# A change to a kernel

A Trainium2 kernel in raw Bass. Each change is traced through the code before it is run; then its result is given, and at the end why.

## The inputs

From the reference program:

~~~python
D_MODEL = 1024
BATCH = 1
SEQ = 256
DEPTH = 2
DEC_BATCH = 8
DEC_SEQ = 8
PAST_LEN = 2048
PAGE_SIZE = 128
BRANCH_WIDTH = D_MODEL // 2
N_BRANCH = 3
LRU_WIDTH = BRANCH_WIDTH
LRU_BLOCKS = 8
LRU_BLOCK = LRU_WIDTH // LRU_BLOCKS
CONV_WIDTH = 4
LRU_C = 8.0
MLA_HEADS = 8
QK_NOPE = 64
QK_ROPE = 32
QK_HEAD = QK_NOPE + QK_ROPE
V_HEAD = BRANCH_WIDTH // MLA_HEADS
Q_LORA = D_MODEL // 4
KV_LORA = D_MODEL // 4
ROPE_THETA = 10000.0
Q_BLOCK = 128
ATTN_SCALE = QK_HEAD ** -0.5
CHUNK = 128
SGU_WIDTH = BRANCH_WIDTH
SGU_GROUPS = 4
SGU_GROUP_DIM = SGU_WIDTH // SGU_GROUPS
D_FF = ((8 * D_MODEL + 3 * 256 - 1) // (3 * 256)) * 256
EPS = 1e-6
NEG_INF = -1e30
OFF_CQ = LRU_WIDTH
OFF_CKV = OFF_CQ + Q_LORA
OFF_KPE = OFF_CKV + KV_LORA
OFF_U = OFF_KPE + QK_ROPE
OFF_V = OFF_U + SGU_WIDTH
OFF_G = OFF_V + SGU_WIDTH
IN_WIDTH = OFF_G + N_BRANCH * D_MODEL
kernel_name = 'hybrid_rglru_mla_chunkmlp_decode_step'
~~~

The reference program's inputs, by name, type and shape:

~~~text
x_prompt: float32 [1, 256, 1024]
x_sample: float32 [8, 8, 1024]
cache_kv_latent: float32 [2, 160, 128, 256]
cache_k_rope: float32 [2, 160, 128, 32]
page_table: int32 [8, 16]
state_rglru_h: float32 [2, 8, 512]
state_rglru_conv: float32 [2, 8, 3, 512]
attn_norm: float32 [2, 1024]
w_in: float32 [2, 1024, 5152]
conv_w: float32 [2, 4, 512]
conv_b: float32 [2, 512]
lru_gate_a_w: float32 [2, 8, 64, 64]
lru_gate_a_b: float32 [2, 8, 64]
lru_gate_x_w: float32 [2, 8, 64, 64]
lru_gate_x_b: float32 [2, 8, 64]
lru_lambda: float32 [2, 512]
q_a_norm: float32 [2, 256]
w_uq: float32 [2, 256, 768]
kv_a_norm: float32 [2, 256]
w_ukv: float32 [2, 256, 1024]
q_nope_norm: float32 [2, 64]
q_rope_norm: float32 [2, 32]
k_nope_norm: float32 [2, 64]
k_rope_norm: float32 [2, 32]
sgu_ln_g: float32 [2, 512]
sgu_ln_b: float32 [2, 512]
sgu_w: float32 [2, 4, 128, 128]
sgu_b: float32 [2, 4, 128]
w_branch: float32 [2, 3, 512, 1024]
w_out: float32 [2, 1024, 1024]
ffn_norm: float32 [2, 1024]
w_gate: float32 [2, 1024, 2816]
w_up: float32 [2, 1024, 2816]
w_down: float32 [2, 2816, 1024]
~~~

## The kernel

This version passes the check below. Parts that the changes do not touch are left out, as marked.

~~~python
from contextlib import ExitStack
import numpy as np
import concourse.bass as bass
from concourse import mybir
DEPTH, D, SEQ, NB, NT = 2, 1024, 256, 8, 8
TS = NB * NT
T = SEQ + TS
KT = D // 128
H, DN, DR, DV = 8, 64, 32, 64
HT = H * NT
KVL = 256
PAGE, NPG, PAST, NPHYS = 128, 16, 2048, 160
NF = 2816 // 128
UNIT = 1024
SLOTS = 3
N_A, N_D, N_E, N_F, N_G = 19, 36, 8, 2 * NF, NF
UNITS = N_A + N_D + N_E + N_F + N_G
U_D, U_E, U_F, U_G = N_A, N_A + N_D, N_A + N_D + N_E, N_A + N_D + N_E + N_F
assert UNITS % SLOTS == 0
EPS = 1e-6
SCALE = float((DN + DR) ** -0.5)
# ... lines 22 to 27 stand in the diff
        at[name] = (n, n + width)
        n += width
    return at, n
VEC, NVEC = _columns((("attn_g", 8), ("ffn_g", 8), ("conv_w", 16), ("conv_b", 4), ("ba", 4), ("bx", 4),
                      ("lam", 4), ("qa_g", 2), ("kva_g", 2), ("qn_g", 1), ("kn_g", 1), ("qr_g", 1),
                      ("kr_g", 1), ("ln_g", 4), ("ln_b", 4), ("h0", 4 * NB), ("conv0", 4 * NB * 3)))
CONST, NCONST = _columns((("ident", 128), ("blk64", 128), ("blk32", 128), ("rot", 128), ("sel", 512),
                          ("cos", T), ("sin", T), ("mask", 384)))
BANK_USES = [36, 36, 36, 35, 14, 18, 15, 7]
def build_program(nc, ins, outs):
# ... lines 38 to 40 left out
    def sb(name, shape, dt=f32, on=None):
        return (on or ctx).enter_context(nc.sbuf_tensor(name, shape, dt))
    x = sb("x", [128, KT, T])
    h_hi, h_lo = sb("h_hi", [128, KT, T], f32r), sb("h_lo", [128, KT, T], f32r)
    raw = sb("raw", [128, SLOTS, UNIT])
# ... lines 46 to 53 left out
    table = sb("table", [1, NB * NPG], i32)
# ... lines 55 to 65 left out
    st1.close()
    y1_hi, y1_lo = sb("y1_hi", [128, 4, T], f32r), sb("y1_lo", [128, 4, T], f32r)
    st = ExitStack()
    comb_hi = sb("comb_hi", [128, 2, 2, 320], f32r, on=st)
    comb_lo = sb("comb_lo", [128, 2, 2, 320], f32r, on=st)
    qabs = sb("qabs", [128, 2, NB, HT], on=st)
# ... lines 72 to 81 stand in the diff
    qn = sb("qn", [128, 4, T], on=st2)
    qpe = sb("qpe", [128, 2, T], on=st2)
    st3 = ExitStack()
    tmp8 = sb("tmp8", [128, KT, T], on=st3)
    cq = sb("cq", [128, 2, T], on=st3)
    cq_hi, cq_lo = sb("cq_hi", [128, 2, T], f32r, on=st3), sb("cq_lo", [128, 2, T], f32r, on=st3)
    ge = sb("ge", [128, 4, T], on=st3)
    wgate = sb("wgate", [128, 2, 4, 128], on=st3)
    wsp = sb("wsp", [128, 4, 128], on=st3)
    wss = sb("wss", [TS, 4, TS], on=st3)
    sbias = sb("sbias", [128, 4, T], on=st3)
# ... lines 93 to 111 stand in the diff
    sraw = sb("sraw", [128, 2, NPG, 128], on=st4)
    prob = sb("prob", [128, NPG, HT], on=st4)
    kss = sb("kss", [128, 2, NPG, H], on=st4)
    m1 = sb("m1", [128, HT], on=st4)
    snp = sb("snp", [TS, HT], on=st4)
    mx = sb("mx", [HT, 1 + HT + 2], on=st4)
    page = [sb(f"page{i}", [128, NPG, PGW], on=st4) for i in (1, 0)][::-1]
    st4.close()
    st.close()
    st5 = ExitStack()
# ... lines 122 to 131 left out
    PS = ctx.enter_context(nc.psum_tensor("PS", [128, 8, 512], f32))
    eps_t = small[:, 47:48]
    def cst(name):
        return const[:, CONST[name][0]:CONST[name][1]]
    def v(name, i=0, n=1):
        return vec[:, VEC[name][0] + i:VEC[name][0] + i + n]
    def f(t):
        return t.bitcast(f32)
# ... lines 140 to 142 left out
    waits_passed = ctx.enter_context(nc.semaphore("waits_passed"))
    class Signal:
        def __init__(self, name, per_layer, credit=0):
            self.sem = ctx.enter_context(nc.semaphore(name))
            self.per_layer, self.credit = per_layer, credit
        def at(self, l, n):
            return l * self.per_layer + (n + self.credit)
    loaded = Signal("inputs_loaded", 0)
# ... lines 151 to 154 left out
    raw_in = [Signal(f"weights_loaded{s}", 16 * UNITS // SLOTS) for s in range(SLOTS)]
    hi_done = Signal("weights_hi", UNITS)
    lo_done = Signal("weights_lo", UNITS)
    unit_done = Signal("unit_done", UNITS, credit=SLOTS)
# ... lines 159 to 233 left out
    ps_mm = Signal("prompt_scores", H)
    ps_max = Signal("prompt_max", H)
    ps_exp = Signal("prompt_exp", H)
    ps_prob = Signal("prompt_prob", H)
    ps_tr = Signal("prompt_prob_transposed", H)
    ps_pT = Signal("prompt_probT", H)
# ... lines 240 to 246 stand in the diff
    pt_mm = Signal("page_transposed", NPG * NB)
    pt_hi = Signal("page_hi", NPG * NB)
    pt_lo = Signal("page_lo", NPG * NB)
    pk_mm = Signal("page_keys", NPG * NB)
    pk_sq = Signal("page_squared", NPG * NB)
    pk_s = Signal("page_scores_copied", NPG * NB)
    pk_r = Signal("page_rotary_copied", NPG * NB)
    pk_ss = Signal("page_norms", NPG * NB)
    s_rs = Signal("seq_rs", NB)
    s_used = Signal("seq_scores_used", NB)
    s_m1 = Signal("seq_page_max", NB)
    s_m1T = Signal("seq_max_transposed", NB)
# ... lines 259 to 262 left out
    s_pv = Signal("seq_pv", NB)
# ... lines 264 to 279 left out
    out_sent = Signal("outputs_sent", 16 * 5)
    y_sent = Signal("y_sent", 0)
    def unit_at(c, i=0, step=0):
        return i * step + c, c % SLOTS, i * (step // SLOTS) + c // SLOTS
# ... lines 284 to 291 stand in the diff
        def last(self, l, b):
            n = self.base[b] + self.inside[b]
            return bank_free[b].at(l, n if self.i is None else self.i * self.step[b] + n)
        def take(self, l, b):
# ... lines 296 to 310 left out
    @block.sync
    def _(sp):
        sp.dma_start(x[:], ins["xT"]).then_inc(loaded.sem, 16)
        sp.dma_start(const[:], ins["consts"]).then_inc(loaded.sem, 16)
# ... lines 315 to 325 stand in the diff
        sp.wait_ge(out_sent.sem, DEPTH * out_sent.per_layer)
    @block.gpsimd
# ... lines 328 to 339 stand in the diff
            pool.dma_start(vec[:], ins["vecs"][bass.ds(l, 1)].rearrange("o p n -> p (o n)")).then_inc(vec_in.sem, 16)
            pool.wait_ge(unit_done.sem, unit_done.at(l, 0))
            pool.sem_inc(waits_passed, 1)
            for t_, n_ in ((wgate, "wgate"), (wsp, "wsp"), (wss, "wss"), (sbias, "sbias")):
                src = ins[n_][bass.ds(l, 1)]
# ... lines 345 to 348 left out
            pool.sem_inc(waits_passed, 1)
            nc.gpsimd.affine_select(out=wsp[:], in_=wsp[:], compare_op=ALU.is_ge, fill=0.0, base=0,
                                    pattern=[[0, 4], [1, 128]], channel_multiplier=-1)
            nc.gpsimd.affine_select(out=wss[:], in_=wss[:], compare_op=ALU.is_ge, fill=0.0, base=0,
                                             pattern=[[0, 4], [1, TS]], channel_multiplier=-1).then_inc(sgu_w.sem, 1)
            pool.wait_ge(kpe_ready.sem, kpe_ready.at(l, 1))
            pool.sem_inc(waits_passed, 1)
            pool.wait_ge(cscaled.sem, cscaled.at(l, 2))
            pool.sem_inc(waits_passed, 1)
            pool.dma_start(outs["lat"][bass.ds(l, 1)].rearrange("o p k t -> p (o k) t"), lat[:]).then_inc(out_sent.sem, 16)
            pool.dma_start(outs["kpe"][bass.ds(l, 1)].rearrange("o p t -> p (o t)"), kpe[0:DR, :]).then_inc(out_sent.sem, 16)
            for n, src in ((0, va), (1, ua)):
                pool.wait_ge(gsq.sem, gsq.at(l, n + 1))
                pool.sem_inc(waits_passed, 1)
# ... lines 363 to 365 left out
                if n == 0:
                    pool.wait_ge(lru_h.sem, lru_h.at(l, 1))
                    pool.sem_inc(waits_passed, 1)
                    pool.dma_start(outs["hlast"][bass.ds(l, 1)].rearrange("o p k t -> p (o k) t"), hlast[:]).then_inc(out_sent.sem, 16)
                    pool.dma_start(outs["convn"][bass.ds(l, 1)].rearrange("o p k b t -> p (o k) b t"), convn[:]).then_inc(out_sent.sem, 16)
            pool.wait_ge(vln.sem, vln.at(l, 1))
            pool.sem_inc(waits_passed, 1)
            pool.dma_start(outs["vrows"][bass.ds(l, 1)].rearrange("o p k t -> p (o k) t"), va[:, :, SEQ:T]).then_inc(out_sent.sem, 16)
            pool.wait_ge(y2_ready.sem, y2_ready.at(l, 1))
            pool.sem_inc(waits_passed, 1)
            pool.wait_ge(y0_ready.sem, y0_ready.at(l, 1))
            pool.sem_inc(waits_passed, 1)
            pool.wait_ge(qpe_ready.sem, qpe_ready.at(l, 1))
            pool.sem_inc(waits_passed, 1)
            pool.wait_ge(out_sent.sem, out_sent.at(l, 80))
            pool.sem_inc(waits_passed, 1)
# ... lines 382 to 394 left out
            pool.sem_inc(waits_passed, 1)
            pat = [[8, NB], [0, H], [1, NT]]
# ... lines 397 to 399 left out
            nc.gpsimd.affine_select(out=snew[:], in_=snew[:], compare_op=ALU.is_ge, fill=MASKED, base=0,
                                                pattern=[[-8, NB], [0, H], [0, NT]], channel_multiplier=1).then_inc(sn_ready.sem, 1)
            pool.wait_ge(abs_ready.sem, abs_ready.at(l, 1))
            pool.sem_inc(waits_passed, 1)
            pool.wait_ge(wk_ready.sem, wk_ready.at(l, 1))
            pool.sem_inc(waits_passed, 1)
            pool.wait_ge(y1p.sem, y1p.at(l, 4))
# ... lines 407 to 415 stand in the diff
                q0 = 0 if par else 288
                for k in range(2):
                    src = qabs[:, k, bass.ds(b, 1), :].rearrange("p o (g c) -> p (o g) c", g=2)
                    nc.gpsimd.tensor_copy(comb_hi[:, k, :, q0:q0 + 32], src)
                pool.drain()
                for k in range(2):
                    src = qabs[:, k, bass.ds(b, 1), :].rearrange("p o (g c) -> p (o g) c", g=2)
# ... lines 423 to 431 stand in the diff
                    s = c % 2
                    src = page[par][:, 4 * c:4 * c + 4, 0:DR].rearrange("p a (o c) -> p a o c", o=1).to_broadcast([128, 4, 2, DR])
                    dst = rope4[:, s].rearrange("p a (o c) -> p a o c", o=4)
# ... lines 435 to 451 stand in the diff
        pe.sem_inc(unit_done.sem, SLOTS)
        for b in range(8):
            pe.sem_inc(bank_free[b].sem, 1)
        pe.wait_ge(loaded.sem, 48)
        pe.wait_ge(consts_set.sem, 2)
        def tiles(out, slot, pairs, first=True, last=True):
            for n, (t, a_hi, a_lo) in enumerate(pairs):
                c = slice(128 * t, 128 * t + 128)
                for m, (w, a) in enumerate(((w_hi, a_hi), (w_hi, a_lo), (w_lo, a_hi))):
                    done = mm(out, w[:, slot, c], a, start=first and n == 0 and m == 0,
                              stop=last and n == len(pairs) - 1 and m == 2)
            return done
        def full_unit(l, u, slot, bank):
            pe.wait_ge(lo_done.sem, lo_done.at(l, u + 1))
            pe.wait_ge(bank_free[bank].sem, banks.take(l, bank))
            tiles(PS[:, bank, 0:T], slot, [(k, h_hi[:, k, :], h_lo[:, k, :]) for k in range(KT)]).then_inc(unit_done.sem, 1)
# ... lines 468 to 477 left out
        def project(l):
# ... lines 479 to 491 left out
            mm(PS[:, 7, 0:T], cst("blk32"), tmp8[:, 4, :], start=True, stop=True).then_inc(cstat.sem, 1)
# ... lines 493 to 496 left out
            mm(PS[:, 4, 0:T], cst("rot"), kpe[:], start=True, stop=True).then_inc(krot_mm.sem, 1)
# ... lines 498 to 500 left out
            for j in range(4):
                pe.wait_ge(conv_done.sem, conv_done.at(l, j + 1))
                for g in range(2):
                    b = 4 + (2 * j + g) % 4
                    pe.wait_ge(bank_free[b].sem, banks.take(l, b))
                    mm(PS[:, b, 0:T], wgate[:, g, j, :], xc[:, j, :], start=True, stop=True).then_inc(lgate_mm.sem, 1)
            pe.wait_ge(clo.sem, clo.at(l, 1))
            for u, ms in ((13, ((0, 1), (1, 2), (2, 3), (3, 0))), (14, ((0, 1), (1, 2)))):
                pe.wait_ge(lo_done.sem, lo_done.at(l, u + 1))
                for m, b in ms:
                    pe.wait_ge(bank_free[b].sem, banks.take(l, b))
                    last = tiles(PS[:, b, 0:T], u % SLOTS, [(2 * m + k, cq_hi[:, k, :], cq_lo[:, k, :]) for k in range(2)])
                    last.then_inc((unit_done if m == len(ms) - 1 else uq_mm).sem, 1)
# ... lines 514 to 534 left out
            for j in range(2):
                pe.wait_ge(bank_free[4 + j].sem, banks.take(l, 4 + j))
                mm(PS[:, 4 + j, 0:T], cst("rot"), qpe[:, j, :], start=True, stop=True).then_inc(qrot_mm.sem, 1)
            pe.wait_ge(vln.sem, vln.at(l, 1))
            for c, b in ((0, 7), (1, 6), (2, 3)):
                n = 128 if c < 2 else TS
                pe.wait_ge(bank_free[b].sem, banks.take(l, b))
                pe.sem_inc(waits_passed, 1)
                for g in range(4):
                    last = nc.tensor.transpose(PS[0:n, b, 128 * g:128 * g + 128], va[:, g, 128 * c:128 * c + n], cst("ident"))
                last.then_inc(vT_mm.sem, 1)
            pe.wait_ge(sgu_w.sem, sgu_w.at(l, 1))
            for g in range(4):
# ... lines 548 to 552 left out
                mm(PS[:, g, SEQ:T], vt(2)[0:TS, 128 * g:128 * g + 128], wss[:, g, :], start=True, stop=True).then_inc(sgu_mm.sem, 1)
        def prepare_attention(l):
# ... lines 555 to 584 left out
            pe.sem_inc(waits_passed, 1)
            for k in range(2):
                last = nc.tensor.transpose(PS[0:TS, 3, 128 * k:128 * k + 128], lat[:, k, SEQ:T], cst("ident"))
# ... lines 588 to 600 left out
        def prompt_attention(l):
# ... lines 602 to 610 left out
            for h in range(H):
# ... lines 612 to 616 left out
                for i in range(3):
                    last = nc.tensor.transpose(PS[:, b, 128 * i:128 * i + 128], sp_[:, h % 2, 128 * i:128 * i + 128], cst("ident"))
                last.then_inc(ps_tr.sem, 1)
                ob = 4 + (h // 2) % 2
                if h % 2 == 0:
                    pe.wait_ge(bank_free[ob].sem, banks.take(l, ob))
                pe.wait_ge(vp_ready.sem, vp_ready.at(l, 2))
                pe.wait_ge(ps_pT.sem, ps_pT.at(l, h + 1))
                o = PS[64 * (h % 2):64 * (h % 2) + 64, ob, :]
# ... lines 626 to 655 stand in the diff
        def seq_max(l, b, par):
            pe.wait_ge(s_m1.sem, s_m1.at(l, b + 1))
            pe.sem_inc(waits_passed, 1)
            nc.tensor.transpose(PS[0:HT, 6 + par, 260:388], m1[:], cst("ident")).then_inc(s_m1T.sem, 1)
        def seq_spread(l, b, par):
            pe.wait_ge(s_diag.sem, s_diag.at(l, b + 1))
            pe.sem_inc(waits_passed, 1)
            mm(PS[:, 6 + par, 388:388 + HT], ones[0:HT, :], mx[:, 1:1 + HT], start=True, stop=True).then_inc(s_mb.sem, 1)
        def seq_values(l, b, par):
            pe.wait_ge(s_exp.sem, s_exp.at(l, b + 1))
            pe.sem_inc(waits_passed, 1)
            o = PS[0:HT, 6 + par, 0:KVL + 2]
            for p in range(NPG):
                mm(o, prob[:, p, :], page[par][:, p, DR:PGW], start=p == 0, stop=False)
            mm(o, snew_of(b), latnew[:], start=False, stop=True).then_inc(s_pv.sem, 1)
        def snew_of(b):
            return snp[:]
        def seq_transpose(l, b, par):
            pe.wait_ge(s_o.sem, s_o.at(l, b + 1))
            pe.sem_inc(waits_passed, 1)
            for k in range(2):
# ... lines 677 to 697 stand in the diff
                pe.wait_ge(bank_free[b].sem, banks.last(l, b))
# ... lines 699 to 709 stand in the diff
            seq_values(l, b, 1)
            seq_transpose(l, b, 1)
            pe.wait_ge(s_done.sem, s_done.at(l, NB))
            pe.wait_ge(pk_s.sem, pk_s.at(l, NB * NPG))
            for j in range(4):
                for h in (2 * j, 2 * j + 1):
                    for k in range(2):
                        last = mm(PS[64 * (h % 2):64 * (h % 2) + 64, j, 0:TS], wv[:, k, 64 * h:64 * h + 64],
                                  olatT[:, k, h, :], start=k == 0, stop=k == 1)
                last.then_inc(yv_mm.sem, 1)
        y_tiles = [(y0_hi, y0_lo), (y1_hi, y1_lo), (y2_hi, y2_lo)]
        def merge(l):
# ... lines 722 to 725 left out
            pe.sem_inc(waits_passed, 1)
            body = [0, 1, 2, 3, 0, 1] + [2, 3, 0, 1, 2, 3]
            with pe.Fori(0, 4) as i:
# ... lines 729 to 731 left out
                for o in range(6):
                    n, b = o % 3, body[6 + o]
                    u, slot = i * 9 + (U_D + 6 + o // 2), (U_D + 6 + o // 2) % SLOTS
                    if o % 2 == 0:
                        pe.wait_ge(lo_done.sem, lo_done.at(l, u + 1))
# ... lines 737 to 739 left out
                    last.then_inc((unit_done if o % 2 else proj_mm).sem, 1)
                banks.leave(4)
        def ffn(l):
            for m in range(KT):
                pe.wait_ge(lo_done.sem, lo_done.at(l, U_E + m + 1))
# ... lines 745 to 747 left out
                tiles(PS[:, m % 4, 0:T], (U_E + m) % SLOTS, [(k, mg_hi[:, k, :], mg_lo[:, k, :]) for k in range(KT)]).then_inc(unit_done.sem, 1)
            norm(l, 1, tmpf)
            pe.wait_ge(h_ready.sem, h_ready.at(l, 8))
            pe.sem_inc(waits_passed, 1)
# ... lines 752 to 758 left out
            def down(u, k, slot, first=False, last=False):
                pe.wait_ge(lo_done.sem, lo_done.at(l, u + 1))
                pe.wait_ge(hid.sem, hid.at(l, k + 1))
                for m in range(KT):
# ... lines 763 to 765 left out
                    if m == KT - 1:
                        ins_.then_inc(unit_done.sem, 1)
# ... lines 768 to 787 left out
    def _(act):
        def A(out, in_, func, **kw):
            return nc.scalar.activation(out, in_, func, **kw)
        def release(b):
            act.drain().then_inc(bank_free[b].sem, 1)
        def split(l, c, i=0, step=0):
            u, s, filled = unit_at(c, i, step)
            act.wait_ge(raw_in[s].sem, raw_in[s].at(l, filled * 16 + 16))
            act.wait_ge(unit_done.sem, unit_done.at(l, u - SLOTS + 1))
            A(w_hi[:, s, :], raw[:, s, :], ACT.Copy).then_inc(hi_done.sem, 1)
# ... lines 798 to 801 left out
        def norm(l, n, tmp):
# ... lines 803 to 814 left out
            for j in range(4):
                act.wait_ge(ht_ready.sem, ht_ready.at(l, 4 * n + j + 1))
                A(h_hi[:, 2 * j:2 * j + 2, :], tmp[:, 2 * j:2 * j + 2, :], ACT.Copy).then_inc(hh_ready.sem, 1)
        def evac(l, u, bank, dst, sq):
            act.wait_ge(unit_done.sem, unit_done.at(l, u + 1))
# ... lines 820 to 824 left out
        def project(l):
# ... lines 826 to 839 left out
            for u, bank in ((5, 1), (6, 2), (7, 3), (8, 0)):
# ... lines 841 to 853 left out
                if u == 6:
# ... lines 855 to 859 left out
                    A(lat_hi[:], lat[:], ACT.Copy).then_inc(chi.sem, 1)
# ... lines 861 to 871 left out
            for m, bank in ((0, 1), (1, 2), (2, 3), (3, 0)):
                if m < 3:
                    act.wait_ge(uq_mm.sem, uq_mm.at(l, m + 1))
                else:
                    act.wait_ge(unit_done.sem, unit_done.at(l, 14))
# ... lines 877 to 881 left out
            for m, bank in ((0, 1), (1, 2)):
                if m < 1:
                    act.wait_ge(uq_mm.sem, uq_mm.at(l, 4))
                else:
                    act.wait_ge(unit_done.sem, unit_done.at(l, 15))
# ... lines 887 to 907 left out
            rs(tmp8[:, 4:6, :], PS[:, 4:6, 0:T], DR).then_inc(qrs.sem, 1)
# ... lines 909 to 925 left out
            A(y0_hi[:], ti[:], ACT.Copy).then_inc(y0h.sem, 1)
# ... lines 927 to 931 left out
            for c, b in ((0, 7), (1, 6), (2, 3)):
                n = 128 if c < 2 else TS
                act.wait_ge(vT_mm.sem, vT_mm.at(l, c + 1))
                A(vt(c)[0:n, :], PS[0:n, b, :], ACT.Copy).then_inc(vT.sem, 1)
# ... lines 936 to 939 left out
            A(y2_hi[:], va[:], ACT.Copy).then_inc(y2h.sem, 1)
        def prepare_attention(l):
            act.wait_ge(y0_ready.sem, y0_ready.at(l, 1))
            act.wait_ge(attw_in.sem, attw_in.at(l, 48))
            A(comb_hi[:, :, :, 32:288], wk_raw[:], ACT.Copy).then_inc(wk_hi.sem, 1)
# ... lines 945 to 955 left out
            for c in range(2):
                act.wait_ge(vp_mm.sem, vp_mm.at(l, c + 1))
                A(vp[:, c, :], PS[:, c, :], ACT.Copy).then_inc(vp_ready.sem, 1)
# ... lines 959 to 966 left out
            A(latnew[:, KVL:], ones[0:TS, 0:2], ACT.Copy).then_inc(latnew_ready.sem, 1)
# ... lines 968 to 972 left out
        def prompt_attention(l):
# ... lines 974 to 980 left out
            for h in range(H):
                if h + 1 < H:
# ... lines 983 to 985 left out
                    act.wait_ge(ps_pv.sem, ps_pv.at(l, h - 1))
                A(pT[:, h % 2, :], PS[:, 2 + h % 2, 0:384], ACT.Copy).then_inc(ps_pT.sem, 1)
                release(2 + h % 2)
                if h % 2:
# ... lines 990 to 1000 stand in the diff
        def seq_exp(l, b):
# ... lines 1002 to 1032 stand in the diff
                act.wait_ge(yv_mm.sem, yv_mm.at(l, j + 1))
                A(y1_hi[:, j, SEQ:T], PS[:, j, 0:TS], ACT.Copy).then_inc(yvh.sem, 1)
        def merge(l):
            with act.Fori(0, 4) as i:
                for j in range(9):
                    split(l, U_D + j + 2, i, 9)
                    if j < 6:
                        act.wait_ge(unit_done.sem, unit_done.at(l, i * 9 + (U_D + j + 1)))
# ... lines 1041 to 1045 left out
                    if j in (7, 8):
                        m = j - 7
                        act.wait_ge(mg_sum.sem, mg_sum.at(l, i * 2 + (m + 1)))
                        A(mg_hi[:, bass.ds(i * 2 + m, 1), :].rearrange("p o t -> p (o t)"), acc[:, m, :], ACT.Copy).then_inc(mgh.sem, 1)
        def ffn(l):
# ... lines 1051 to 1059 left out
            for j in range(4):
                act.wait_ge(ht_ready.sem, ht_ready.at(l, 4 + j + 1))
                A(h_hi[:, 2 * j:2 * j + 2, :], tmpf[:, 2 * j:2 * j + 2, :], ACT.Copy).then_inc(hh_ready.sem, 1)
            def hidden(fi, c, i, step, bank, s):
                u = i * step + c
                split(l, c + 2, i, step)
                act.wait_ge(unit_done.sem, unit_done.at(l, u + 1))
# ... lines 1067 to 1070 left out
                A(dst, fhd[:, s, :], ACT.Copy).then_inc(ff_h.sem, 1)
# ... lines 1072 to 1081 left out
        act.wait_ge(loaded.sem, 48)
# ... lines 1083 to 1090 left out
    def _(dve):
        V = nc.vector
        def release(b):
            dve.drain().then_inc(bank_free[b].sem, 1)
        def split(l, c, i=0, step=0):
            u, s, _ = unit_at(c, i, step)
            dve.wait_ge(hi_done.sem, hi_done.at(l, u + 1))
            V.tensor_tensor(w_lo[:, s, :], raw[:, s, :], f(w_hi[:, s, :]), ALU.subtract).then_inc(lo_done.sem, 1)
        def lo(out, whole, hi_):
            return V.tensor_tensor(out, whole, f(hi_), ALU.subtract)
        def over(t, n, at=1):
# ... lines 1102 to 1270 left out
        def prepare_attention(l):
            dve.wait_ge(wk_hi.sem, wk_hi.at(l, 1))
            lo(comb_lo[:, :, :, 32:288], wk_raw[:], comb_hi[:, :, :, 32:288]).then_inc(wk_ready.sem, 1)
# ... lines 1274 to 1292 left out
            V.tensor_copy(snew[:].rearrange("p b (h t) -> p h b t", h=H),
                                       PS[0:TS, 2, :].rearrange("p (h b t) -> p h b t", h=H, b=NB)).then_inc(sn_copied.sem, 1)
            release(2)
        def prompt_attention(l):
# ... lines 1297 to 1306 left out
            for h in range(H):
# ... lines 1308 to 1314 left out
                V.tensor_scalar_mul(sp_[:, s, 128:384], sp_[:, s, 128:384], cols[:, 7:8]).then_inc(ps_prob.sem, 1)
# ... lines 1316 to 1322 left out
        def page_lo(l, b, p):
            dve.wait_ge(pt_hi.sem, pt_hi.at(l, b * NPG + (p + 1)))
            lo(lt_lo[:, p % 2, :], PS[:, 4 + p % 2, 0:256], lt_hi[:, p % 2, 0:256]).then_inc(pt_lo.sem, 1)
        def nope(par):
            return sraw[:, par, :, 0:HT].rearrange("p a (h t) -> p a h t", h=H)
        def scaled_scores(l, b, par):
# ... lines 1329 to 1331 left out
        def add_rotary(l, b, par):
            dve.drain()
            V.tensor_tensor(prob[:], prob[:], sraw[:, par, :, HT:2 * HT], ALU.add).then_inc(s_used.sem, 1)
        def of_seq(t, b):
            return t[:, b, :] if isinstance(b, int) else t[:, bass.ds(b, 1), :].rearrange("p o c -> p (o c)")
        def page_max(l, b, par):
# ... lines 1338 to 1340 left out
            V.tensor_tensor(m1[0:TS, :], m1[0:TS, :], of_seq(snew, b), ALU.max).then_inc(s_m1.sem, 1)
        def row_max(l, b, par):
# ... lines 1343 to 1345 left out
            V.tensor_scalar_mul(mx[:, 1:1 + HT], cst("ident")[0:HT, 0:HT], mx[:, 0:1]).then_inc(s_diag.sem, 1)
        def shift(l, b, par):
            dve.wait_ge(s_mb.sem, s_mb.at(l, b + 1))
            mb = PS[:, 6 + par, 388:388 + HT]
            V.tensor_tensor(prob[:], prob[:], over(mb, NPG), ALU.subtract)
            V.tensor_tensor(snp[:], of_seq(snew, b), mb[0:TS], ALU.subtract).then_inc(s_sub.sem, 1)
        def normalise(l, b, par):
            dve.wait_ge(s_pv.sem, s_pv.at(l, b + 1))
            V.reciprocal(mx[:, 1 + HT:2 + HT], PS[0:HT, 6 + par, KVL:KVL + 1])
            dve.drain()
            V.tensor_scalar_mul(olat[:], PS[0:HT, 6 + par, 0:KVL], mx[:, 1 + HT:2 + HT]).then_inc(s_o.sem, 1)
        def keep(l, b, par):
            dve.wait_ge(s_oT.sem, s_oT.at(l, b + 1))
            for k in range(2):
# ... lines 1360 to 1384 stand in the diff
                dve.wait_ge(yvh.sem, yvh.at(l, j + 1))
                lo(y1_lo[:, j, SEQ:T], PS[:, j, 0:TS], y1_hi[:, j, SEQ:T]).then_inc(y1_ready.sem, 1)
        def merge(l):
            with dve.Fori(0, 4) as i:
                for j in range(9):
# ... lines 1390 to 1392 left out
                    for o in {6: (0, 1), 7: (2, 3), 8: (4, 5)}[j]:
                        m, n, b = o // 3, o % 3, (2, 3, 0, 1, 2, 3)[o]
                        if o % 2:
                            dve.wait_ge(unit_done.sem, unit_done.at(l, i * 9 + (U_D + j + 1)))
# ... lines 1397 to 1410 left out
                    if j in (7, 8):
                        m = j - 7
                        dve.wait_ge(mgh.sem, mgh.at(l, i * 2 + (m + 1)))
                        lo(mg_lo[:, bass.ds(i * 2 + m, 1), :].rearrange("p o t -> p (o t)"), acc[:, m, :],
                                 mg_hi[:, bass.ds(i * 2 + m, 1), :].rearrange("p o t -> p (o t)")).then_inc(mg.sem, 1)
        def ffn(l):
            for m in range(KT):
                split(l, U_E + m + 2)
                dve.wait_ge(unit_done.sem, unit_done.at(l, U_E + m + 1))
# ... lines 1420 to 1422 left out
            def hidden(fi, c, i, step, gb, ub, s):
# ... lines 1424 to 1429 left out
                dve.wait_ge(unit_done.sem, unit_done.at(l, u + 2))
# ... lines 1431 to 1435 left out
                else:
                    lo(hid_lo[:, bass.ds(fi, 1), :].rearrange("p o t -> p (o t)"), fhd[:, s, :],
                              hid_hi[:, bass.ds(fi, 1), :].rearrange("p o t -> p (o t)")).then_inc(hid.sem, 1)
# ... lines 1439 to 1447 left out
            for m in range(KT):
                if m < KT - 1:
                    dve.wait_ge(down_mm.sem, down_mm.at(l, m + 1))
                else:
                    dve.wait_ge(unit_done.sem, unit_done.at(l, UNITS))
# ... lines 1453 to 1455 left out
        dve.wait_ge(loaded.sem, 48)
        dve.wait_ge(consts_set.sem, 2)
        dve.sem_inc(x_ready.sem, KT)
        dve.sem_inc(h_ready.sem, 1)
        dve.sem_inc(mg_sum.sem, 1)
# ... lines 1461 to 1532 left out
def _layout(p):
    L = range(DEPTH)
    ukv = p["w_ukv"].reshape(DEPTH, 2, 128, H, DN + DV)
    cache = np.concatenate([p["cache_k_rope"], p["cache_kv_latent"]], -1).reshape(DEPTH * NPHYS, PAGE, DR + KVL)
# ... lines 1537 to 1554 left out
def kernel(**inputs):
# ... lines 1556 to 1560 left out
    ins = {k: nc.dram_tensor("in_" + k, list(a.shape), mybir.dt.from_np(a.dtype), kind="ExternalInput").ap() for k, a in arrays.items()}
# ... lines 1562 to 1576 left out
~~~

## The check

Each version is built for the chip and then run in the instruction-level simulator with its race detector on. The run must end, and the outputs must be finite and agree with the reference within bounds. A version can fail by a data race, a semaphore race, a deadlock, NaN or inf, wrong values, a read of memory that it has not written, or a refusal by the build. The simulator fills memory that was never written with NaN and refuses most reads of bytes that still belong to an earlier tile.

## Change 1, to the kernel above

~~~diff
--- before.py
+++ after.py
@@ -22,6 +22,7 @@
 GELU_C = float(np.sqrt(2.0 / np.pi))
 PGW = DR + KVL + 2
 MASKED = -1e30
+TAIL_RS, TAIL_MAX, TAIL_SPREAD, TAIL_EXP, TAIL_VALUES, TAIL_TRANSPOSE = 0, 4, 6, 7, 9, 12
 def _columns(parts):
     at, n = {}, 0
     for name, width in parts:
@@ -72,10 +73,9 @@
     q128 = sb("q128", [128, NB, HT], f32r, on=st)
     latnew = sb("latnew", [TS, KVL + 2], on=st)
     snew = sb("snew", [TS, NB, HT], on=st)
-    olatT = sb("olatT", [128, 2, H, TS], on=st)
-    olat = sb("olat", [HT, KVL], on=st)
     wv = sb("wv", [128, 2, H * DV], on=st)
     st2 = ExitStack()
+    sp_ = sb("sp_", [128, 2, 384], on=st2)
     lat = sb("lat", [128, 2, T], on=st2)
     lat_hi, lat_lo = sb("lat_hi", [128, 2, T], f32r, on=st2), sb("lat_lo", [128, 2, T], f32r, on=st2)
     kpe = sb("kpe", [128, T], on=st2)
@@ -93,19 +93,23 @@
     rt = sb("rt", [128, 2, T], on=st3)
     st3.close()
     st3 = ExitStack()
-    wk_raw = sb("wk_raw", [128, 2, 2, 256], on=st3)
+    st_w = ExitStack()
+    wk_raw = sb("wk_raw", [128, 2, 2, 256], on=st_w)
+    st_w.close()
+    pT = sb("pT", [128, 2, 384], on=st3)
+    pst = sb("pst", [128, 2, 8], on=st3)
+    gap = sb("gap", [128, 240], on=st3)
     wkT = sb("wkT", [128, 4, 256], on=st3)
     kT = sb("kT", [128, 4, T], on=st3)
     ksq = sb("ksq", [128, 4, T], on=st3)
     vp = sb("vp", [128, 2, H * DV], on=st3)
-    sp_ = sb("sp_", [128, 2, 384], on=st3)
-    pT = sb("pT", [128, 2, 384], on=st3)
-    pst = sb("pst", [128, 2, 8], on=st3)
     qz = sb("qz", [128, H, T], on=st3)
     qpz = sb("qpz", [128, H, T], on=st3)
     st3.close()
     st2.close()
     st4 = ExitStack()
+    olatT = sb("olatT", [128, 2, H, TS], on=st4)
+    olat = sb("olat", [HT, KVL], on=st4)
     lt_hi, lt_lo = sb("lt_hi", [128, 2, 384], f32r, on=st4), sb("lt_lo", [128, 2, 256], f32r, on=st4)
     ksqp = sb("ksqp", [128, 2, 512], on=st4)
     rope4 = sb("rope4", [128, 2, 4, 128], f32r, on=st4)
@@ -240,7 +244,8 @@
     ps_pv = Signal("prompt_pv", H)
     y1h = Signal("y1_hi_prompt", 4)
     y1p = Signal("y1_prompt", 4)
-    page_in = [Signal(f"pages_loaded{i}", 16 * NPG * NB // 2) for i in range(2)]
+    page_in = [[Signal(f"pages_loaded{i}_{c}", 16 * 4 * NB // 2) for c in range(4)] for i in range(2)]
+    p_free = Signal("prompt_buffers_free", 1)
     r4h = Signal("page_rotary_hi", 4 * NB)
     r4 = Signal("page_rotary_split", 4 * NB)
     qc = Signal("queries_placed", NB)
@@ -284,8 +289,10 @@
     tmp8_flat = tmp8[:].rearrange("p k t -> p (k t)")
     def vt(c):
         return tmp8_flat[:, 512 * c:512 * c + 512]
-    def seq_of(t, b, n=1):
-        return t[:, bass.ds(b * n, n)]
+    def pages_in(b, par):
+        return (b - par) * (2 * 16) + 4 * 16
+    def first_pages(b, p):
+        return isinstance(b, int) and b == 0 and p < 2
     class Banks:
         def __init__(self):
             self.base, self.inside, self.i, self.step = [0] * 8, [0] * 8, None, None
@@ -315,11 +322,34 @@
         sp.dma_start(table[:], ins["page_table"]).then_inc(loaded.sem, 16)
         for s in range(SLOTS):
             sp.dma_start(raw[:, s, :], ins["stream"][s]).then_inc(raw_in[s].sem, 16)
-        with sp.Fori(0, DEPTH * UNITS // SLOTS - 1) as g:
-            for s in range(SLOTS):
-                sp.wait_ge(lo_done.sem, g * SLOTS + (s + 1))
-                sp.dma_start(raw[:, s, :], ins["stream"][bass.ds(g * SLOTS + (s + SLOTS), 1)].rearrange(
-                    "o p n -> p (o n)")).then_inc(raw_in[s].sem, 16)
+        def stream(l, first, groups):
+            with sp.Fori(0, groups) as g:
+                for s in range(SLOTS):
+                    sp.wait_ge(lo_done.sem, l * UNITS + (g * SLOTS + (first * SLOTS + s + 1)))
+                    sp.dma_start(raw[:, s, :], ins["stream"][bass.ds(l * UNITS + (g * SLOTS + (first * SLOTS + s + SLOTS)), 1)].rearrange(
+                        "o p n -> p (o n)")).then_inc(raw_in[s].sem, 16)
+        def load_pages(l, b, par):
+            for p in range(NPG):
+                at = sp.value_load(table[0:1, bass.ds(b * NPG + p, 1)], min_val=0, max_val=NPHYS - 1)
+                sp.dma_start(page[par][:, p, 0:DR + KVL],
+                             ins["cache"][bass.ds(l * NPHYS + at, 1)].rearrange("o p n -> p (o n)")
+                             ).then_inc(page_in[par][p // 4].sem, 16)
+        def layer(l, groups):
+            stream(l, 0, 1)
+            sp.wait_ge(unit_done.sem, unit_done.at(l, 0))
+            load_pages(l, 0, 0)
+            stream(l, 1, 6)
+            sp.wait_ge(p_free.sem, p_free.at(l, 1))
+            load_pages(l, 1, 1)
+            with sp.Fori(1, NB // 2) as i:
+                for par in range(2):
+                    sp.wait_ge(s_pv.sem, s_pv.at(l, i * 2 + (par - 1)))
+                    load_pages(l, i * 2 + par, par)
+            stream(l, 7, groups)
+        sp.wait_ge(loaded.sem, 48)
+        with sp.Fori(0, DEPTH - 1) as l:
+            layer(l, UNITS // SLOTS - 7)
+        layer(DEPTH - 1, UNITS // SLOTS - 8)
         sp.wait_ge(x_ready.sem, (DEPTH * 2 + 1) * KT)
         sp.dma_start(outs["yT"], x[:]).then_inc(y_sent.sem, 16)
         sp.wait_ge(y_sent.sem, 16)
@@ -328,12 +358,6 @@
     def _(pool):
         nc.gpsimd.memset(ones[:], 1.0).then_inc(consts_set.sem, 1)
         pool.wait_ge(loaded.sem, 48)
-        def load_pages(l, b, par):
-            for p in range(NPG):
-                at = pool.value_load(table[0:1, bass.ds(b * NPG + p, 1)], min_val=0, max_val=NPHYS - 1)
-                pool.dma_start(page[par][:, p, 0:DR + KVL],
-                               ins["cache"][bass.ds(l * NPHYS + at, 1)].rearrange("o p n -> p (o n)")
-                               ).then_inc(page_in[par].sem, 16)
         with pool.Fori(0, DEPTH) as l:
             pool.wait_ge(h_ready.sem, h_ready.at(l, 0))
             pool.sem_inc(waits_passed, 1)
@@ -407,9 +431,8 @@
             pool.sem_inc(waits_passed, 1)
             for i in range(2):
                 nc.gpsimd.memset(page[i][:, :, DR + KVL:PGW], 1.0)
-            load_pages(l, 0, 0)
-            load_pages(l, 1, 1)
-            def sequence(b, par, first_pair, last=False):
+            pool.drain().then_inc(p_free.sem, 1)
+            def sequence(b, par, first_pair):
                 if not first_pair:
                     pool.wait_ge(pk_mm.sem, pk_mm.at(l, (b - 1) * NPG))
                     pool.sem_inc(waits_passed, 1)
@@ -423,9 +446,9 @@
                     last_ = nc.gpsimd.tensor_tensor(comb_lo[:, k, :, q0:q0 + 32], src,
                                                     f(comb_hi[:, k, :, q0:q0 + 32]), ALU.subtract)
                 last_.then_inc(qc.sem, 1)
-                pool.wait_ge(page_in[par].sem, page_in[par].at(l, ((b - par) // 2 + 1) * 16 * NPG if isinstance(b, int) else (b - par) * (8 * NPG) + 16 * NPG))
-                pool.sem_inc(waits_passed, 1)
                 for c in range(4):
+                    pool.wait_ge(page_in[par][c].sem, page_in[par][c].at(l, pages_in(b, par)))
+                    pool.sem_inc(waits_passed, 1)
                     if c >= 2 or not (isinstance(b, int) and b == 0):
                         pool.wait_ge(pt_mm.sem, pt_mm.at(l, b * NPG + (4 * c - 4)))
                         pool.sem_inc(waits_passed, 1)
@@ -435,17 +458,11 @@
                     nc.gpsimd.tensor_copy(dst[:, :, 0:2, :], src).then_inc(r4h.sem, 1)
                     pool.drain()
                     nc.gpsimd.tensor_tensor(dst[:, :, 2:4, :], src, f(dst[:, :, 0:2, :]), ALU.subtract).then_inc(r4.sem, 1)
-                if not (isinstance(b, int) and b == 0) and not last:
-                    pool.wait_ge(s_pv.sem, s_pv.at(l, b))
-                    pool.sem_inc(waits_passed, 1)
-                    load_pages(l, b + 1, 1 - par)
             sequence(0, 0, True)
             sequence(1, 1, True)
-            with pool.Fori(1, NB // 2 - 1) as i:
+            with pool.Fori(1, NB // 2) as i:
                 sequence(2 * i, 0, False)
                 sequence(2 * i + 1, 1, False)
-            sequence(NB - 2, 0, False)
-            sequence(NB - 1, 1, False, last=True)
     @block.tensor
     def _(pe):
         mm = nc.tensor.matmul
@@ -626,30 +643,34 @@
                 mm(o[:, 0:256], vp[:, 0, 64 * h:64 * h + 64], pT[:, h % 2, 0:256], start=True, stop=False)
                 mm(o[:, 128:256], vp[:, 1, 64 * h:64 * h + 64], pT[:, h % 2, 256:384], start=False, stop=True).then_inc(ps_pv.sem, 1)
         def transposes(l, b, p, par):
-            tb, s = 4 + p % 2, p % 2
-            if not (isinstance(b, int) and b == 0 and p < 2):
+            s = p % 2
+            if not first_pages(b, p):
                 pe.wait_ge(pt_lo.sem, pt_lo.at(l, b * NPG + (p - 1)))
                 pe.wait_ge(pt_hi.sem, pt_hi.at(l, b * NPG + (p - 1)))
-                pe.wait_ge(pk_r.sem, pk_r.at(l, b * NPG + (p - 1)))
-            pe.wait_ge(r4.sem, r4.at(l, b * 4 + (p // 4 + 1)))
+            if p % 4 == 0:
+                pe.wait_ge(page_in[par][p // 4].sem, page_in[par][p // 4].at(l, pages_in(b, par)))
+                pe.wait_ge(r4.sem, r4.at(l, b * 4 + (p // 4 + 1)))
             for k in range(2):
-                nc.tensor.transpose(PS[:, tb, 128 * k:128 * k + 128], page[par][:, p, DR + 128 * k:DR + 128 * k + 128], cst("ident"))
-            nc.tensor.transpose(PS[:, tb, 256:384], f(rope4[:, (p // 4) % 2, p % 4, :]), cst("ident")).then_inc(pt_mm.sem, 1)
-        def keys(l, b, p, par):
+                nc.tensor.transpose(PS[:, 4 + s, 128 * k:128 * k + 128], page[par][:, p, DR + 128 * k:DR + 128 * k + 128], cst("ident"))
+            nc.tensor.transpose(PS[:, 4 + s, 256:384], f(rope4[:, (p // 4) % 2, p % 4, :]), cst("ident")).then_inc(pt_mm.sem, 1)
+        def keys(l, b, p, par, between):
             s = p % 2
             pe.wait_ge(pt_hi.sem, pt_hi.at(l, b * NPG + (p + 1)))
             pe.wait_ge(pt_lo.sem, pt_lo.at(l, b * NPG + (p + 1)))
             if p == 0:
                 pe.wait_ge(qc.sem, qc.at(l, b + 1))
-            if not (isinstance(b, int) and b == 0 and p < 2):
+            if not first_pages(b, p):
                 pe.wait_ge(pk_s.sem, pk_s.at(l, b * NPG + (p - 1)))
-            mm(PS[:, 4 + s, 384:448], lt_hi[:, s, 256:384], q128_of(b), start=True, stop=True)
+                pe.wait_ge(pk_r.sem, pk_r.at(l, b * NPG + (p - 1)))
+            mm(PS[:, 2 * s, 320:384], lt_hi[:, s, 256:384], q128_of(b), start=True, stop=True)
             c0 = 0 if par else 32
             for k in range(2):
                 for n, (a, w) in enumerate(((lt_hi, comb_hi), (lt_hi, comb_lo), (lt_lo, comb_hi))):
                     for g in range(2):
                         last = mm(PS[:, 2 * s + g, c0:c0 + 288], a[:, s, 128 * k:128 * k + 128], w[:, k, g, c0:c0 + 288],
                                   start=k == 0 and n == 0, stop=k == 1 and n == 2)
+                if k == 0:
+                    between()
             last.then_inc(pk_mm.sem, 1)
         def q128_of(b):
             return q128[:, bass.ds(b, 1), :].rearrange("p o c -> p (o c)") if not isinstance(b, int) else q128[:, b, :]
@@ -677,21 +698,21 @@
                 last = nc.tensor.transpose(PS[:, 6 + par, 260 + 64 * k:324 + 64 * k], olat[:, 128 * k:128 * k + 128],
                                            cst("ident")[0:HT, 0:HT])
             last.then_inc(s_oT.sem, 1)
-        def sequence(l, b, par, tail):
-            pe.wait_ge(page_in[par].sem, page_in[par].at(l, (b // 2 + 1) * 16 * NPG if isinstance(b, int) else (b - par) * (8 * NPG) + 16 * NPG))
-            transposes(l, b, 0, par)
-            transposes(l, b, 1, par)
+        def sequence(l, b, par, tail=True, last=False):
             for p in range(NPG):
-                keys(l, b, p, par)
-                if p + 2 < NPG:
-                    transposes(l, b, p + 2, par)
-                if tail and p == 3:
+                def two_pages_on():
+                    if p + 2 < NPG:
+                        transposes(l, b, p + 2, par)
+                    elif not last:
+                        transposes(l, b + 1, p + 2 - NPG, 1 - par)
+                keys(l, b, p, par, two_pages_on)
+                if tail and p == TAIL_MAX:
                     seq_max(l, b - 1, 1 - par)
-                if tail and p == 5:
+                if tail and p == TAIL_SPREAD:
                     seq_spread(l, b - 1, 1 - par)
-                if tail and p == 9:
+                if tail and p == TAIL_VALUES:
                     seq_values(l, b - 1, 1 - par)
-                if tail and p == 12:
+                if tail and p == TAIL_TRANSPOSE:
                     seq_transpose(l, b - 1, 1 - par)
         def pages(l):
             for b in range(8):
@@ -699,11 +720,13 @@
             pe.wait_ge(sn_ready.sem, sn_ready.at(l, 1))
             pe.wait_ge(latnew_ready.sem, latnew_ready.at(l, 1))
             pe.wait_ge(q128_ready.sem, q128_ready.at(l, 1))
-            sequence(l, 0, 0, False)
-            sequence(l, 1, 1, True)
-            with pe.Fori(1, NB // 2) as i:
-                sequence(l, 2 * i, 0, True)
-                sequence(l, 2 * i + 1, 1, True)
+            transposes(l, 0, 0, 0)
+            transposes(l, 0, 1, 0)
+            sequence(l, 0, 0, tail=False)
+            with pe.Fori(0, NB // 2 - 1) as i:
+                sequence(l, 2 * i + 1, 1)
+                sequence(l, 2 * i + 2, 0)
+            sequence(l, NB - 1, 1, last=True)
             b = NB - 1
             seq_max(l, b, 1)
             seq_spread(l, b, 1)
@@ -990,11 +1013,8 @@
                     act.wait_ge(ps_pv.sem, ps_pv.at(l, h + 1))
                     A(y1_hi[:, h // 2, 0:SEQ], PS[:, 4 + (h // 2) % 2, 0:SEQ], ACT.Copy).then_inc(y1h.sem, 1)
         def page_hi(l, b, p):
-            s = p % 2
             act.wait_ge(pt_mm.sem, pt_mm.at(l, b * NPG + (p + 1)))
-            if not (isinstance(b, int) and b == 0 and p < 2):
-                act.wait_ge(pk_mm.sem, pk_mm.at(l, b * NPG + (p - 1)))
-            A(lt_hi[:, s, :], PS[:, 4 + s, 0:384], ACT.Copy).then_inc(pt_hi.sem, 1)
+            A(lt_hi[:, p % 2, :], PS[:, 4 + p % 2, 0:384], ACT.Copy).then_inc(pt_hi.sem, 1)
         def seq_rs(l, b, par):
             act.wait_ge(pk_ss.sem, pk_ss.at(l, b * NPG + NPG))
             rs(kss[:, par], kss[:, par], DN).then_inc(s_rs.sem, 1)
@@ -1002,31 +1022,34 @@
             act.wait_ge(s_sub.sem, s_sub.at(l, b + 1))
             A(prob[:], prob[:], ACT.Exp, scale=SCALE)
             A(snp[:], snp[:], ACT.Exp, scale=SCALE).then_inc(s_exp.sem, 1)
-        def sequence(l, b, par, tail):
+        def sequence(l, b, par, tail=True, last=False):
             q0 = 0 if par else 288
-            page_hi(l, b, 0)
-            if tail:
-                seq_rs(l, b - 1, 1 - par)
             if not (isinstance(b, int) and b < 2):
                 act.wait_ge(s_used.sem, s_used.at(l, b - 1))
             for p in range(NPG):
                 s = p % 2
-                if p + 1 < NPG:
-                    page_hi(l, b, p + 1)
                 act.wait_ge(pk_mm.sem, pk_mm.at(l, b * NPG + (p + 1)))
-                if not (isinstance(b, int) and b == 0 and p < 2):
+                if p + 2 < NPG:
+                    page_hi(l, b, p + 2)
+                elif not last:
+                    page_hi(l, b + 1, p + 2 - NPG)
+                if not first_pages(b, p):
                     act.wait_ge(pk_ss.sem, pk_ss.at(l, b * NPG + (p - 1)))
                 A(ksqp[:, s, :].rearrange("p (g c) -> p g c", g=2), PS[:, 2 * s:2 * s + 2, 32:288], ACT.Square).then_inc(pk_sq.sem, 1)
                 A(sraw[:, par, p, 0:HT].rearrange("p (g c) -> p g c", g=2), PS[:, 2 * s:2 * s + 2, q0:q0 + 32], ACT.Copy).then_inc(pk_s.sem, 1)
-                if tail and p == 7:
+                if tail and p == TAIL_RS:
+                    seq_rs(l, b - 1, 1 - par)
+                if tail and p == TAIL_EXP:
                     seq_exp(l, b - 1)
         def pages(l):
             act.wait_ge(y1p.sem, y1p.at(l, 4))
-            sequence(l, 0, 0, False)
-            sequence(l, 1, 1, True)
-            with act.Fori(1, NB // 2) as i:
-                sequence(l, 2 * i, 0, True)
-                sequence(l, 2 * i + 1, 1, True)
+            page_hi(l, 0, 0)
+            page_hi(l, 0, 1)
+            sequence(l, 0, 0, tail=False)
+            with act.Fori(0, NB // 2 - 1) as i:
+                sequence(l, 2 * i + 1, 1)
+                sequence(l, 2 * i + 2, 0)
+            sequence(l, NB - 1, 1, last=True)
             seq_rs(l, NB - 1, 1)
             seq_exp(l, NB - 1)
             for j in range(4):
@@ -1360,25 +1383,29 @@
                 last = V.tensor_copy(olatT[:, k, :, bass.ds(b * NT, NT)],
                                      PS[:, 6 + par, 260 + 64 * k:324 + 64 * k].rearrange("p (h t) -> p h t", h=H))
             last.then_inc(s_done.sem, 1)
-        TAIL = {0: scaled_scores, 1: add_rotary, 2: page_max, 4: row_max, 6: shift, 10: normalise, 13: keep}
-        def sequence(l, b, par, tail):
-            page_lo(l, b, 0)
+        TAIL = {TAIL_RS: scaled_scores, TAIL_RS + 1: add_rotary, TAIL_RS + 2: page_max, TAIL_MAX: row_max,
+                TAIL_SPREAD: shift, TAIL_VALUES: normalise, TAIL_TRANSPOSE: keep}
+        def sequence(l, b, par, tail=True, last=False):
             for p in range(NPG):
                 s = p % 2
-                if p + 1 < NPG:
-                    page_lo(l, b, p + 1)
                 dve.wait_ge(pk_mm.sem, pk_mm.at(l, b * NPG + (p + 1)))
-                V.tensor_copy(sraw[:, par, p, HT:2 * HT], PS[:, 4 + s, 384:448]).then_inc(pk_r.sem, 1)
+                V.tensor_copy(sraw[:, par, p, HT:2 * HT], PS[:, 2 * s, 320:384]).then_inc(pk_r.sem, 1)
+                if p + 2 < NPG:
+                    page_lo(l, b, p + 2)
+                elif not last:
+                    page_lo(l, b + 1, p + 2 - NPG)
                 dve.wait_ge(pk_sq.sem, pk_sq.at(l, b * NPG + (p + 1)))
                 V.tensor_reduce(kss[:, par, p, :], ksqp[:, s, :].rearrange("p (h c) -> p h c", h=H), AX.X, ALU.add).then_inc(pk_ss.sem, 1)
-                if tail and p in TAIL:
-                    TAIL[p](l, b - 1, 1 - par)
+                if tail and p - 1 in TAIL:
+                    TAIL[p - 1](l, b - 1, 1 - par)
         def pages(l):
-            sequence(l, 0, 0, False)
-            sequence(l, 1, 1, True)
-            with dve.Fori(1, NB // 2) as i:
-                sequence(l, 2 * i, 0, True)
-                sequence(l, 2 * i + 1, 1, True)
+            page_lo(l, 0, 0)
+            page_lo(l, 0, 1)
+            sequence(l, 0, 0, tail=False)
+            with dve.Fori(0, NB // 2 - 1) as i:
+                sequence(l, 2 * i + 1, 1)
+                sequence(l, 2 * i + 2, 0)
+            sequence(l, NB - 1, 1, last=True)
             for step in TAIL.values():
                 step(l, NB - 1, 1)
             for j in range(4):
~~~

### Trace

1. The hunks in order.
 - Constants name the tail steps.
 - `olatT` and `olat` move from `st` to the front of `st4`, and `sp_` moves from the second `st3` to `st2`. `wk_raw` gets its own stack `st_w`, closed at once, so `pT`, `pst` and `gap` take its bytes.
 - `page_in` becomes 2x4 signals, and `p_free` is new.
 - `seq_of` goes; `pages_in` and `first_pages` come.
 - The sync queue gets `stream`, `load_pages` and `layer`; gpsimd loses `load_pages`, increments `p_free` and waits per quarter.
 - PE moves the rotary scores from bank 4+s columns 384:448 to bank 2s columns 320:384, and places transposes inside `keys`, two pages on and across sequences.
 - ACT and DVE follow with `page_hi` and `page_lo` two pages ahead, and loops of (2i+1, 2i+2).

2. Weight stream counts. UNITS = 19+36+8+44+22 = 129, which is 43 groups. Layer 0 issues 1+6+36 = 43 groups and layer 1 issues 1+6+35 = 42. That makes 85 = 2*43-1, the old count. Before the wait on `p_free` the highest wait is `lo_done` at 21 (g=5, s=2, first=1), and the loads reach unit 23. Units 0..18 belong to projection, and the merge loop begins its splits at U_D+2 = 21. So units 19 and 20 should be split earlier, though those lines are left out. Units 21 to 23 are already in flight when the queue parks. No cycle shows here.

3. Page counts. Each quarter signal gets 4 pages x 16 = 64 per sequence of its parity, 256 per layer, which matches `16 * 4 * NB // 2`. `pages_in(0,0)` = 64, `pages_in(2,0)` = 128, `pages_in(7,1)` = 6*32+64 = 256. A buffer has the next sequence's load issued only after `s_pv.at(l, b-1)`: for b=2 that is count 1, meaning sequence 0's values are done; for b=7 it is count 6, sequence 5. So only one load per signal is in flight, and the reuse of a page buffer is ordered by `seq_values`.

4. Where does page 0 lie while it is loaded early? `layer` does `stream(l, 0, 1)`, then `sp.wait_ge(unit_done.sem, unit_done.at(l, 0))`, then `load_pages(l, 0, 0)`. That wait is l*129+3, which covers the preceding layer only. In layer 0 it is met by PE's opening `pe.sem_inc(unit_done.sem, SLOTS)`. So page 0 is filled during this layer's projection, and its bytes must be free through projection and prompt attention. Old code loaded after `y1p`; that protection is removed for page 0 and kept for page 1 through `p_free`.

5. Add the bytes per partition, from the common base of `st2` and `st4` (T=320). `st2`: sp_ 3072, lat 2560, lat_hi and lat_lo 5120, kpe 1280, qn 5120, qpe 2560, in all 19712. First `st3`: tmp8 10240, cq 2560, cq_hi/lo 5120, ge 5120, wgate 4096, wsp 2048, wss 1024, sbias 5120, rt 2560, in all 37888, so it ends at 57600. Second `st3`: pT 3072 + pst 64 + gap 960 = 4096, wkT 4096, kT 5120, ksq 5120, vp 4096, qz 10240, qpz 10240, in all 43008. It ends at 62720, and `qpz` covers 52480..62720.

6. `st4`: olatT 4096, olat 1024, lt_hi 3072, lt_lo 2048, ksqp 4096, rope4 4096, sraw 16384, prob 4096, kss 1024, m1 256, snp 256, mx 67*4 = 268. The sum is 40716. The comprehension runs over (1, 0), so page1 comes first with 16*290*4 = 18560 and page0 begins at 59276. Rounding of `mx` would add some tens of bytes. The first `st3` at 57600 is clear of it. The second, at 62720, is not: 62720-59276 = 3444 bytes shared. The hunk numbering shows that no declaration in these stacks is hidden.

7. Which bytes? Offset 6796 in `qpz` is within head 5 (1280 bytes a head), so part of head 5 and all of heads 6 and 7 lie under page0's pages 0, 1 and most of 2 (1160 bytes each). `load_pages` writes columns 0:288 of these on 128 partitions.

8. Could something order the DMA against `qpz`? `page_in` is waited on by gpsimd in `sequence` and by PE in `transposes`, both after prompt attention. The weight loads that follow on the sync queue raise only `raw_in`. The lines writing `qpz` are left out, but it shares memory with the projection buffers and must be rebuilt each layer, after the load is issued. No printed wait places the load after this layer's `qpz` reads. This is a data race, likely; if pages land after `qpz` is written, head 6 and 7 queries also become cache values.

9. Does `pT` over `wk_raw` close? `wk_raw` is read by DVE for `wk_ready`, and the prompt softmax comes later on DVE. The first `pT` write on ACT comes after `ps_tr`, which follows a DVE signal `ps_prob` of the same layer. The printed DVE order covers it. The next layer's `wk_raw` load is after `y0_ready`, far past.

10. PSUM: the rotary matmul writes bank 2s, 320:384, and the key matmuls write at most 32:320, so columns are disjoint. Clearing the bits later in that bank does not touch a finished one-matmul group. But who reads the bank? DVE `V.tensor_copy(..., PS[:, 2 * s, 320:384])` waits only on `pk_mm`. ACT's Square and Copy on `PS[:, 2 * s:2 * s + 2, ...]` wait on `pk_mm` and on an older `pk_ss`. `pk_sq` is waited on after the DVE copy, so nothing separates the two readers. The PSUM page of the Trainium skill says that a ScalarE read with a VectorE read of one bank and quadrant raises a collision even at disjoint columns. ACT runs `page_hi(p+2)` first, which makes the overlap depend on timing. Old code kept rotary in bank 4+s.

11. Banks 4+s: ACT reads after `pt_mm`, DVE after `pt_hi`, and PE rewrites after `pt_lo` at p-1 of the new count. `lt_hi` is rewritten only after ACT has waited on `pk_mm` of page p; `page_lo` follows the same wait. These hold.

12. Weighing: the early page0 load over `qpz` lacks a wait that puts it after this layer's `qpz` reads, and comes first, in layer 0. The unordered ACT and DVE reads of bank 2s are a second fault of the same class, met later. Wrong values could follow, but the race detector should speak before the comparison. The forecast is a data race.

Verdict before the run: it fails with a data race (chance of passing: 8 in 100).

### Result

The version read memory that it had not written, or went out of bounds.

~~~text
RuntimeError: Attempt to read data for sbuf tensor page0 (id: 81) accessed memory that's potentially conflicting with
  - qpz (line 43, 
~~~

## Trying a fix

Steps 4 to 8 found this: the message's `page0` is the buffer filled early, and `qpz` is the owner whose bytes, 59276 to 62720, it shares. Only the first quarter, ending at 63916, meets them. That quarter must land after `p_free`; a shift up needs SBUF space not proven free.

~~~diff
--- before.py
+++ after.py
@@ -329,6 +329,6 @@
                     sp.dma_start(raw[:, s, :], ins["stream"][bass.ds(l * UNITS + (g * SLOTS + (first * SLOTS + s + SLOTS)), 1)].rearrange(
                         "o p n -> p (o n)")).then_inc(raw_in[s].sem, 16)
-        def load_pages(l, b, par):
-            for p in range(NPG):
+        def load_pages(l, b, par, pages=range(NPG)):
+            for p in pages:
                 at = sp.value_load(table[0:1, bass.ds(b * NPG + p, 1)], min_val=0, max_val=NPHYS - 1)
                 sp.dma_start(page[par][:, p, 0:DR + KVL],
@@ -338,7 +338,8 @@
             stream(l, 0, 1)
             sp.wait_ge(unit_done.sem, unit_done.at(l, 0))
-            load_pages(l, 0, 0)
+            load_pages(l, 0, 0, range(4, NPG))
             stream(l, 1, 6)
             sp.wait_ge(p_free.sem, p_free.at(l, 1))
+            load_pages(l, 0, 0, range(4))
             load_pages(l, 1, 1)
             with sp.Fori(1, NB // 2) as i:
~~~

Pages 4 to 15 start above `qpz` and stay early; pages 0 to 3 overwrite it only after `y1p` and `p_free`. Each quarter still counts 64, and nothing needed for `p_free` waits on a page, so no cycle appears. The remaining risks are left-out buffers under the early quarters, and the unordered ACT and DVE reads of bank `2 * s` from step 10, if the check flags two reads. A pass is more likely than not. Chance of passing: 72 in 100.

The patched version failed with a data race.

~~~text
PsumBankConflict: PSUM bank conflict (core 0): Activation READ(PS) and the earlier DVE READ(PS) both use PSUM bank 0, partitions 0-31, and nothing orders them: the earlier instruction is DVE instruction #213 and engine Activation is only synchronized with DVE instructions through #211. Two engines may not access one 2048-byte PSUM bank within the same 32-partition quadrant at the same time, reads included and whether or not their bytes overlap (here partitions 0-127 on DVE and 0-127 on Activation): the bank is one single-ported RAM per partition and the hardware does not arbitrate. On trn2 the NEFF runs to completion and NRT reports TRAINIUM_NC_ERROR_TYPE_PSUM_COLLISION (NRT_EXEC_COMPLETED_WITH_ERR, code 1004), a colliding read can return corrupted data and a colliding Activation or DVE write is mostly dropped; measured for every pairing of a PE write, an Activation read or write and a DVE read or write in one block, clean across quadrants and across banks. Order the two with a semaphore wait, or put them on different banks. (neuron-cc's scheduler fences such pairs, in a pass concour
~~~

### A second try, on top of the first

The read refusal over `qpz` is gone; the second fault of step 10 now shows. The message pairs an Activation read with DVE instruction #213 on PSUM bank 0, while Activation follows DVE only through #211. For `s` = 0, `V.tensor_copy` reads `PS[:, 2 * s, 320:384]`, and ACT's Square and Copy read banks `2 * s` and `2 * s + 1`. Both sides wait only for `pk_mm` of that page; ACT's `pk_ss` wait counts an older page. The change moved rotary out of bank `4 + s` and so made them neighbours. ACT must follow this page's `pk_r`, which counts b*NPG+p+1. A wait there also covers `s` = 1, bank 2, and keeps the new PSUM layout. In banks 4 and 5 `pt_hi` already orders `page_lo` after ACT, and only PE and DVE use banks `6 + par` in the tail.

~~~diff
--- before.py
+++ after.py
@@ -1035,4 +1035,5 @@
                 elif not last:
                     page_hi(l, b + 1, p + 2 - NPG)
+                act.wait_ge(pk_r.sem, pk_r.at(l, b * NPG + (p + 1)))
                 if not first_pages(b, p):
                     act.wait_ge(pk_ss.sem, pk_ss.at(l, b * NPG + (p - 1)))
~~~

DVE raises `pk_r` first after `pk_mm`, before it needs this page's `pk_sq` or the next `pt_hi`, so the wait makes no cycle. The reverse direction holds: PE's `keys` waits for `pk_s` and `pk_r` of two pages back before DVE can read that bank again. Later `pk_r` increments follow the counted ones on DVE. A further fault hidden behind this one, in left-out lines or at the layer boundary, is the remaining risk. Chance of passing: 80 in 100.

The patched version passed the check.

The run confirms that both faults are gone in the check; the patched version was not run on a chip. After the first patch `page0` and `qpz` still share bytes, but the pages that lie there are loaded only after the prompt phase has finished with `qpz`; the `pk_r` wait orders the two PSUM readers. That no left-out buffer is in use under pages 4 to 15 while they load early rests on the run, not on the printed lines. Given up are the early load of pages 0 to 3 into `page0` and any overlap of ACT's key-score reads with DVE's rotary copy of the same page. No run tested the `pk_r` wait without the first patch. The printed lines show no further place to mend.

## Why change 1 failed

The checker refuses most reads of bytes that still belong to another tensor. Before the change, gpsimd's wait on `y1p` stood ahead of the load. A chip would be harmed too (not run): no printed wait keeps the `qpz` writes off loaded cache rows. For the second fault, the PSUM page of the Trainium skill forbids two engines in one bank and quadrant at once, reads included; separate banks had protected the rotary copy.

The trace in hindsight. Steps 4 to 8 reached the cause and their sums recount correctly. Step 12 went wrong on the first run's result: "the race detector should speak before the comparison". It weighed a race only against wrong values and never against the ownership check stated under "The check", which "refuses most reads of bytes that still belong to an earlier tile". Step 8's "This is a data race" was not borne out by the run, and it spelled out only the case of pages landing late. The course of the run is that the pages land first, `qpz` is filled over them, and `page0` is read only after prompt attention.

Step 10's second fault was hidden in the first run and shown by the second, which the check reports as a data race. Step 12's "of the same class" therefore agrees with how the check files it, though two reads of one bank are a bank collision and not a race on bytes. Step 10's "at most 32:320" holds for even sequences only; odd ones write 0:288, which is also clear of 320:384. The patched version keeps both readers on that bank and orders them with `pk_r`.

To carry over. When a load is moved ahead of a phase whose buffers share its address range, add up both stacks in bytes. If another tensor is written in the shared bytes between the load and its read, forecast the checker's ownership refusal, and a race as well where nothing orders that write after the load. When a result moves to another PSUM bank, list every engine that touches that bank in the same quadrants, reads included, and see that each pair of accesses on different engines is ordered.
